# A change to a kernel

A Trainium2 kernel in Tile. Each change is traced through the code before it is run; then its result is given, and at the end why.

## The inputs

From the reference program:

~~~python
D_MODEL = 1024
BATCH = 1
SEQ = 512
DEPTH = 2
GRID_W = 64
CTX_LEN = 256
N_MIXERS = 3
Q_BLOCK = 128
ROPE_THETA = 10000.0
NORM_EPS = 1e-6
N_MOD = 6
MLA_HEADS = 8
MLA_Q_LORA = 512
MLA_KV_LORA = 256
MLA_NOPE = 128
MLA_ROPE = 64
MLA_V = 128
CONV_WIDTH = 3
CONV_DIM = D_MODEL
GQA_HEADS = 16
GQA_KV_HEADS = 8
GQA_HEAD_DIM = 128
MOE_GROUPS = 4
MOE_EXPERTS_PER_GROUP = 8
MOE_EXPERTS = MOE_GROUPS * MOE_EXPERTS_PER_GROUP
MOE_TOP_K = 2
MOE_FF = 512
MOE_BLOCK = 128
kernel_name = "hybrid_mla_conv_gqa_hier_moe_dit"
~~~

The reference program's inputs, by name, type and shape:

~~~text
x: float32 [1, 512, 1024]
c: float32 [1, 1024]
ctx: float32 [1, 256, 1024]
c_ctx: float32 [1024]
w_mod: float32 [2, 1024, 6144]
b_mod: float32 [2, 6144]
norm_mix_g: float32 [2, 1024]
norm_ffn_g: float32 [2, 1024]
mla_w_dq: float32 [1, 1024, 512]
mla_g_q: float32 [1, 512]
mla_w_uq: float32 [1, 512, 1536]
mla_w_dkv: float32 [1, 1024, 320]
mla_g_kv: float32 [1, 256]
mla_w_ukv: float32 [1, 256, 2048]
mla_w_o: float32 [1, 1024, 1024]
conv_w_in: float32 [1, 1024, 3072]
conv_w: float32 [1, 3, 1024]
conv_w_out: float32 [1, 1024, 1024]
gqa_w_qkv: float32 [0, 1024, 4096]
gqa_q_norm_g: float32 [0, 128]
gqa_k_norm_g: float32 [0, 128]
gqa_w_o: float32 [0, 2048, 1024]
moe_w_group: float32 [2, 1024, 4]
moe_b_group: float32 [2, 4]
moe_w_expert: float32 [2, 1024, 32]
moe_b_expert: float32 [2, 32]
moe_w_gate: float32 [2, 32, 1024, 512]
moe_w_up: float32 [2, 32, 1024, 512]
moe_w_down: float32 [2, 32, 512, 1024]
final_norm_g: float32 [1024]
~~~

## The kernel

This version passes the check below. Parts that the changes do not touch are left out, as marked.

~~~python
from contextlib import ExitStack
import numpy as np
import concourse.bass as bass
import concourse.tile as tile
from concourse import mybir
from concourse._compat import with_exitstack
F32 = mybir.dt.float32
F32R = mybir.dt.float32r
BF16 = mybir.dt.bfloat16
I32 = mybir.dt.int32
AF = mybir.ActivationFunctionType
ALU = mybir.AluOpType
AX = mybir.AxisListType.X
PSUM = bass.MemoryType.PSUM
P = 128
D = 1024
SEQ = 512
# ... lines 18 to 26 left out
EXPERTS = 32
GROUPS = 4
PER = 8
FF = 512
SLOTS = 64
# ... lines 32 to 34 left out
NTAB = 5
C_ID = 0
C_IOTA = C_ID + P
# ... lines 38 to 49 left out
def _constants():
# ... lines 51 to 62 left out
    for t in range(4):
        for a in range(2):
            at = t * 32 + a * half
            k[:, C_COST + at:C_COST + at + half] = cos[a, t * P:(t + 1) * P]
            k[:, C_SINT + at:C_SINT + at + half] = sin[a, t * P:(t + 1) * P]
# ... lines 68 to 74 left out
def backbone(ctx: ExitStack, tc: tile.TileContext, A, out):
    nc = tc.nc
    sync, act, dve, pool, pe = nc.sync, nc.scalar, nc.vector, nc.gpsimd, nc.tensor
    keep = ctx.enter_context(tc.tile_pool(name="keep", bufs=1))
# ... lines 79 to 87 left out
    def split(hi, lo, src, lo_engine=dve):
        act.copy(hi, src)
        lo_engine.tensor_sub(lo, src, hi.bitcast(F32))
# ... lines 91 to 103 left out
    for r in range(2):
        act.activation(cond[:, :, r], craw[:, r, :], AF.Silu)
# ... lines 106 to 124 left out
    ident = kc[:, C_ID:C_ID + P]
    iota = kc[:, C_IOTA:C_IOTA + SEQ]
# ... lines 127 to 133 left out
    R = keep.tile([P, 4, EXPERTS, NTAB], BF16, name="R")
    posm = keep.tile([P, 4, EXPERTS], F32, name="posm")
    novi = keep.tile([1, EXPERTS], I32, name="novi")
    wayi = keep.tile([1, EXPERTS], I32, name="wayi")
# ... lines 138 to 141 left out
    def mod_product(mps, mv, j, first, last):
        for i in range(4):
            pe.matmul(mps[32 * i:32 * i + 32, :], cond[:, j, :], mv[:, i // 2, i % 2],
                      start=first, stop=last, tile_position=(0, 32 * i))
    def mod_finish(psum, macc, l, g):
        nr = 2 if (l, g) == (0, 0) else 1
        tps = psum.tile([P, 4, P], F32, tag="s1", name=f"mtp{l}{g}")
        for q in range(4):
            pe.transpose(tps[:, q, :], macc[:, :, q], ident)
# ... lines 151 to 163 left out
    def mod_steps(psum, wacc, l, v, h, blk, by_pool):
# ... lines 165 to 169 left out
        def step(j):
            w, c = mv[j // 4][:, j % 4], lat[:, j:j + 1]
            if j == 0:
                act.activation(wacc, w, AF.Identity, scale=c)
            elif by_pool:
                if j % 2:
                    dve.tensor_scalar_mul(w, w, c)
                else:
                    act.activation(w, w, AF.Identity, scale=c)
# ... lines 179 to 181 left out
        def finish():
            ps = psum.tile([P, 8], F32, tag="s1", name=f"mps{l}{v}{h}")
            wv = wacc.rearrange("k (p j) -> k p j", j=8)
            hs = slice(64 * h, 64 * h + 64)
            for j in range(8):
                pe.matmul(ps[hs, j:j + 1], wv[:, :, j], ones[:, :1], start=True, stop=True, tile_position=(0, 64 * h))
# ... lines 188 to 191 left out
    def diag_rows(diag, col, engine=dve):
        engine.tensor_mul(diag.rearrange("k (p j) -> k p j", j=8),
                       ident.unsqueeze(2).to_broadcast([P, P, 8]),
# ... lines 195 to 208 left out
    def sq_sum(dst, src, width, junk):
        act.activation(junk[:, :width], src, AF.Square, accum_out=dst)
    def norms(srcs, junk):
# ... lines 212 to 217 left out
        def step(i):
            at = 10 * (i // 2) + i % 2
            sq_sum(nrm[:, at:at + 1], srcs[i], D, junk(i))
# ... lines 221 to 223 left out
    def keep_clock(psum, tag, n, name, after=None):
        ps = psum.tile([P, 512], F32, tag=tag, name=f"idle{name}")
        if after is not None:
            pe.matmul(ps[:, :P], ones, after, start=True, stop=True)
        for i in range(n):
            pe.matmul(ps, tri_b, tri_b.unsqueeze(1).to_broadcast([P, 4, P]), start=True, stop=True)
    def transposed(tp, src):
        v = src.rearrange("t (p j) -> t j p", j=8)
        for j in range(8):
            pe.transpose(tp[j // 4][:, j % 4, :], v[:, j, :], ident)
    STEPS = SEQ // SLOTS + 1
    gates = {(l, e, i): None for l in range(DEPTH) for e in range(EXPERTS) for i in range(4)}
    downs = {}
    def load_gates(l, n, big):
        e, h, w = n // 4, n % 4 // 2, ("moe_w_gate", "moe_w_up")[n % 2]
        if e < EXPERTS:
            b = (ozblk if n % 11 in (2, 3) else big)(f"gu{l}_{n}", F32).rearrange("p (j f) -> p j f", j=4)
            sync.dma_start(b, A[w][l, e].rearrange("(p j) f -> p j f", j=8)[:, 4 * h:4 * h + 4, :])
            gates[l, e, n % 4] = b
    def load_down(l, e):
        if e < EXPERTS:
            downs[l, e] = []
            for h in range(2):
                b = wblk(f"d{l}_{e}_{h}").rearrange("p (q f) -> p q f", q=2)
                sync.dma_start(b, A["moe_w_down"][l, e][256 * h:256 * h + 256].rearrange("(q p) f -> p q f", q=2))
                downs[l, e].append(b)
    def wo_half(w, nm, dh, rawblk, blk):
# ... lines 251 to 258 left out
        def make(kh, k):
# ... lines 260 to 262 left out
            s = slice(k * 512, (k + 1) * 512)
# ... lines 264 to 268 left out
    def out_projection(psum, sp, l, hi, lo, halves, x, big, within, per_tile, begun):
# ... lines 270 to 273 left out
        for dh in range(2):
            wh, wl = halves[dh]
            for t in range(4):
                ps, done = begun.get(n) or (psum.tile([P, 512], F32, tag="s1", name=f"op{l}{dh}{t}"), [])
                for k in range(len(done), 8):
                    s = slice(k % 4 * 512, (k % 4 + 1) * 512)
# ... lines 280 to 282 left out
                if n == len(begun) // 2:
                    for h in range(2):
                        gps = psum.tile([P, 512], F32, tag="s1", name=f"g1ps{l}{h}")
                        pe.matmul(gps, ones, diag[:, h * 512:(h + 1) * 512], start=True, stop=True)
                        act.copy(g1[:, h * 512:(h + 1) * 512], gps)
                    diag_rows(diag, mcol[:, l, 5, 0, :], pool)
                if n == 3:
                    gps = psum.tile([P, 512], F32, tag="s1", name=f"g2ps{l}")
                    for h in range(2):
                        pe.matmul(gps[64 * h:64 * h + 64, :], ones[:, :64], diag[:, h * 512:(h + 1) * 512],
                                  start=True, stop=True, tile_position=(0, 64 * h))
                    act.copy(diag[:, :512], gps)
# ... lines 295 to 304 left out
    def router_parts(psum, sp, l, x, big):
        NL = GROUPS + EXPERTS
# ... lines 307 to 318 left out
        tb = big(f"rtmp{l}")
        dve.memset(tb[:, :1], 0.0)
        fparts = [big(f"fp{l}{i}", BF16).rearrange("p (w f) -> p w f", w=4) for i in range(3)]
        def part(t, w):
            return (fparts[t][:, w] if t < 3 else fparts[w][:, 3]).rearrange("k (j p) -> k j p", j=8)
        def weights():
# ... lines 325 to 328 left out
            act.copy(dg[:NL, 0:1], ps[:NL, 0:1])
            dve.tensor_scalar_mul(dg[:NL], ident[:NL, :NL], dg[:NL, 0:1])
# ... lines 331 to 333 left out
        def shifts():
# ... lines 335 to 337 left out
            act.copy(shr, ps)
        def square(t):
            if t == 0:
                hold["xn"] = big(f"xn{l}").rearrange("p (b f) -> p b f", b=2)
                hold["fT"] = tb[:, D:].rearrange("p (j t) -> p j t", j=8)
# ... lines 343 to 347 left out
        def parts_of(t, w):
            v = hold["xn"][:, t % 2].rearrange("k (p j) -> k j p", j=8)
            act.copy(part(t, w), v)
            if w < 2:
                (dve if w and t < 2 else pool).tensor_sub(v, v, part(t, w))
# ... lines 353 to 355 left out
        def turned(t):
            tp, fT = hold[t], hold["fT"]
            act.copy(fT[:, :4], tp[0])
            dve.tensor_copy(fT[:, 4:], tp[1])
        def logits(t):
# ... lines 361 to 365 left out
            act.copy(lT[:NL], ps[:NL])
        def logits_turn(t):
            lT = hold["lT", t]
            pt = hold["pt", t] = psum.tile([P, NL], F32, tag="s1", name=f"lgt{l}{t}")
            pe.transpose(pt, lT[:NL], ident[:NL, :NL])
        def logits_out(t):
            dve.scalar_tensor_tensor(lg[:, t, :], hold["pt", t], hold["r", t], shr, op0=ALU.mult, op1=ALU.add)
        def exp_tables():
            act.activation(nrm[:, 31:], ones[:, :1], AF.Exp)
        def route():
            at = [0]
            def new(*shape):
                n = int(np.prod(shape))
                v = tb[:, at[0]:at[0] + n]
                at[0] += n
                if len(shape) == 2:
                    v = v.rearrange("p (a b) -> p a b", b=shape[1])
                elif len(shape) == 3:
# ... lines 384 to 406 left out
            keep_clock(psum, "s1", 18, f"a{l}")
            cmp = new(EXPERTS, STEPS)[:1]
            th, tw = new(STEPS)[:1], new(STEPS)[:1]
            dve.tensor_scalar(th, iota[:1, :STEPS], SLOTS / 2, SLOTS / 2, op0=ALU.mult, op1=ALU.add)
            dve.tensor_scalar(tw, iota[:1, :STEPS], float(SLOTS), -float(SLOTS), op0=ALU.mult, op1=ALU.add)
# ... lines 412 to 436 left out
            keep_clock(psum, "s1", 12, f"q{l}", q.rearrange("p a b -> p (a b)"))
            dve.tensor_reduce(k, q, axis=AX, op=ALU.min)
            dve.tensor_tensor(gh, ig, wide(gk, GROUPS), op=ALU.is_equal)
            dve.tensor_tensor(o[0], ie, wide(k, PER), op=ALU.is_equal)
# ... lines 441 to 446 left out
            dve.tensor_tensor(o[1], ie, wide(k, PER), op=ALU.is_equal)
            dve.tensor_add(q, o[0], o[1])
            asg = sp.tile([P, 4, EXPERTS], BF16, tag="asg", name=f"asg{l}")
            ghe = gh.unsqueeze(3).to_broadcast([P, 4, GROUPS, PER])
            dve.tensor_mul(asg.rearrange("p t (g e) -> p t g e", g=GROUPS), deep(q), ghe)
            pp = psum.tile([P, 4, EXPERTS], F32, tag="s1", name=f"pp{l}")
            for t in range(4):
                for u in range(t + 1):
                    pe.matmul(pp[:, t, :], tri_b if u == t else ones_b, asg[:, u, :], start=u == 0, stop=u == t)
            cp = psum.tile([1, EXPERTS], F32, tag="s1", name=f"cp{l}")
            for u in range(4):
                pe.matmul(cp, ones_b[:, :1], asg[:, u, :], start=u == 0, stop=u == 3)
            keep_clock(psum, "s1", 10, f"b{l}")
            dve.tensor_reduce(gk, gq, axis=AX, op=ALU.add)
            w = [new(4, GROUPS), new(4, GROUPS)]
            for i in range(2):
                dve.tensor_mul(q, ep, o[i])
                dve.tensor_reduce(w[i].rearrange("p t g -> p (t g)"), q, axis=AX, op=ALU.add)
            p1 = new(4, EXPERTS)
            dve.scalar_tensor_tensor(p1, pp, 1.0, asg, op0=ALU.add, op1=ALU.mult)
            dve.tensor_scalar_add(posm, p1, -1.0)
            cs = new(EXPERTS)[:1]
            act.copy(cs, cp)
            def rest():
                dve.tensor_tensor(cmp, cs.unsqueeze(2).to_broadcast([1, EXPERTS, STEPS]),
                                  th.unsqueeze(1).to_broadcast([1, EXPERTS, STEPS]), op=ALU.is_gt)
                dve.tensor_reduce(cs, cmp, axis=AX, op=ALU.add)
                dve.tensor_copy(novi, cs)
                dve.tensor_scalar_min(cs, cs, 4.0)
                dve.tensor_copy(wayi, cs)
                ws_ = new(4, GROUPS)
                dve.tensor_add(ws_, w[0], w[1])
                dve.reciprocal(ws_, ws_)
                dve.tensor_mul(ws_, ws_, gh)
                dve.tensor_mul(ws_, ws_, wide(gk, GROUPS))
                for i in range(2):
                    dve.tensor_mul(w[i], w[i], ws_)
                    dve.tensor_mul(o[i], o[i], wide(w[i].rearrange("p t g -> p (t g)"), PER))
                dve.tensor_add(q, o[0], o[1])
                left = q.rearrange("p (t g) e -> p t (g e)", g=GROUPS)
                for n in range(3):
                    dve.tensor_copy(R[:, :, :, 2 + n], left)
                    if n < 2:
                        dve.tensor_sub(left, left, R[:, :, :, 2 + n])
                act.activation(cs, cs, AF.Silu)
            return rest
        return square, root, scaled, parts_of, turn, turned, logits, logits_turn, logits_out, route, part, weights, shifts, exp_tables
    def moe(l, x, big, part, weights, gain, start, step, ahead=lambda i: None):
        with ExitStack() as st:
            psum = st.enter_context(tc.tile_pool(name=f"mps{l}", bufs=1, space=PSUM))
            mp = st.enter_context(tc.tile_pool(name=f"mp{l}", bufs=1))
            tA, tB = ozblk(f"mA{l}", F32), ozblk(f"mB{l}", F32)
# ... lines 499 to 505 stand in the diff
            tab = mp.tile([P, EXPERTS + 2, 2], F32, name=f"tab{l}")
            tabh = mp.tile([P, EXPERTS, 2], F32, name=f"tabh{l}")
            sel = mp.tile([P, 2], F32, name=f"sel{l}")
            NB = 2
            def onehot(pos, first, nb, tag):
                pt = mp.tile([P, 4, nb, SLOTS], BF16, tag=f"pt{nb}", bufs=nb, name=f"pt{l}_{tag}")
                dve.tensor_tensor(pt, pos.unsqueeze(3).to_broadcast([P, 4, nb, SLOTS]),
                                  iota[:, first:first + SLOTS].unsqueeze(1).unsqueeze(1).to_broadcast([P, 4, nb, SLOTS]),
                                  op=ALU.is_equal)
                return pt
            def table(pt, r, nb, c0, tag, n=SLOTS):
                tb = psum.tile([P, nb, NTAB], F32, tag="xt", name=f"tb{l}_{tag}")
                for i in range(nb):
                    for t in range(4):
                        for h in range(P // n):
                            pe.matmul(tb[n * h:n * h + n, i, :], pt[:, t, i, :n], r[:, t, i, :],
                                      start=t == 0, stop=t == 3, tile_position=(0, n * h))
                cc = slice(c0, c0 + nb)
# ... lines 524 to 570 stand in the diff
            def weighted(y, tw, onehots=True, lo_engine=pool):
                dve.scalar_tensor_tensor(ys, y, tw[:, 1:2], g2, op0=ALU.mult, op1=ALU.mult)
                y0, y1 = yst[:, 0], yst[:, 1]
                act.copy(y0[:64], ys[:64])
                act.copy(y1[64:], ys[64:])
# ... lines 576 to 582 stand in the diff
                    cps = psum.tile([P, 512], F32, tag="c", bufs=3, name=f"c{l}_{tag}_{n}")
                    pe.matmul(cps, ohs[:, t * P:(t + 1) * P], yst[:, h], start=True, stop=True)
                    xs = x[t][:, 512 * h:512 * h + 512]
                    dve.tensor_add(xs, xs, cps)
            def block(e, pos, first, tag):
                pt = onehot(pos, first, 1, tag)
                xr = psum.tile([P, 512], F32, tag="xt", name=f"xr{l}_{tag}")
                for t in range(4):
                    for w in range(3):
                        for h in range(2):
                            pe.matmul(xr[64 * h:64 * h + 64, :], pt[:, t, 0, :], part(t, w)[:, 4 * h:4 * h + 4, :],
                                      start=t == 0 and w == 0, stop=t == 3 and w == 2, tile_position=(0, 64 * h))
                act.copy(ys, xr)
                table(pt, R[:, :, e:e + 1, :], 1, EXPERTS, tag)
                tx = psum.tile([P, 4, 2, SLOTS], F32, tag="ht", name=f"tx{l}_{tag}")
                for j in range(4):
                    pe.transpose(tx[:, j], ys[:, j * P:(j + 1) * P], ident)
                for j in range(4):
                    for h in range(2):
                        k = 4 * h + j
                        act.activation(xTo[:, k, :], tx[:, j, h], AF.Identity,
                                       bias=mcol[:, l, 3, 0, k:k + 1], scale=mcol[:, l, 4, 0, k:k + 1])
                slo, hTo = ys[:, :256], ys[:, 256:]
                for q in range(2):
                    c = slice(q * P, (q + 1) * P)
                    gu = psum.tile([P, 2, P], F32, tag="o" if q == 0 else "c", bufs=1 if q == 0 else 3, name=f"gu{l}_{tag}{q}")
                    for j in range(8):
                        j = 4 * (j % 2) + j // 2
                        for s in range(2):
                            for h in range(2):
                                pe.matmul(gu[64 * h:64 * h + 64, s], xTo[:, j, :],
                                          gates[l, e, j // 4 * 2 + s][:, j % 4, 256 * h + q * P:256 * h + (q + 1) * P],
                                          start=j == 0 and s == 0, stop=j == 7 and s == 1, tile_position=(0, 64 * h))
                    act.activation(slo[:, c], gu[:, 0], AF.Silu)
                    dve.tensor_mul(slo[:, c], slo[:, c], gu[:, 1])
                y = psum.tile([P, 512], F32, tag="ht", name=f"y{l}_{tag}")
                dve.tensor_scalar(ohs, iota, tab[:, EXPERTS, 0:1], None, op0=ALU.is_equal)
                for q in range(2):
                    c = slice(q * P, (q + 1) * P)
                    tp = psum.tile([P, P], F32, tag="xt", name=f"htp{l}_{tag}{q}")
                    pe.transpose(tp, slo[:, c], ident)
                    act.copy(hTo[:, c], tp)
                    for k in (q, q + 2):
                        for h in range(2):
                            pe.matmul(y[64 * h:64 * h + 64, :], hTo[:, q * P + k // 2 * 64:q * P + k // 2 * 64 + 64],
                                      downs[l, e][k // 2][:, k % 2, 512 * h:512 * h + 512],
                                      start=k == 0, stop=k == 3, tile_position=(0, 64 * h))
                y0, y1 = yst[:, 0], yst[:, 1]
                cs = [slice(q * 256, (q + 1) * 256) for q in range(2)]
                for c in cs:
                    dve.scalar_tensor_tensor(ys[:, c], y[:, c], tab[:, EXPERTS, 1:2], g2[:, c], op0=ALU.mult, op1=ALU.mult)
                    act.copy(y0[:64, c], ys[:64, c])
                    act.copy(y1[64:, c], ys[64:, c])
                for c in cs:
                    dve.tensor_sub(y0[64:, c], ys[:64, c], y0[:64, c].bitcast(F32))
                    dve.tensor_sub(y1[:64, c], ys[64:, c], y1[64:, c].bitcast(F32))
                for q, c in enumerate(cs):
                    for t in range(4):
                        cps = psum.tile([P, 2, 256], F32, tag="c", bufs=3, name=f"c{l}_{tag}_{t}{q}")
                        for h in range(2):
                            pe.matmul(cps[:, h], ohs[:, t * P:(t + 1) * P], yst[:, h, c], start=True, stop=True)
                        xs = x[t].rearrange("k (h f) -> k h f", h=2)[:, :, c]
                        dve.tensor_add(xs, xs, cps)
# ... lines 646 to 653 stand in the diff
            def tables(b):
                es = slice(b * NB, (b + 1) * NB)
                pts[b] = onehot(posm[:, :, es], 0, NB, f"b{b}")
                def rest(n=0):
                    table(pts[b], R[:, :, es, :], NB, b * NB, f"b{b}n{n}")
                    for g in range(4):
                        dve.tensor_copy(tabh[32 * g:32 * g + 32, es], tab[64 * (g // 2):64 * (g // 2) + 32, es])
                return rest
            act.copy(g2, gain)
# ... lines 663 to 669 stand in the diff
            rest1 = tables(1)
            def ahead_of(e):
                b, j0 = e // NB + 1, 4 * (e % NB)
                if e == 0:
                    b, js, lists = 0, (range(4), range(4, 8)), range(1, 2)
                elif e == 1:
# ... lines 676 to 756 stand in the diff
            way = way_of(0)
            for e in range(EXPERTS):
                b = e // NB
# ... lines 760 to 778 stand in the diff
                weighted(y, sel, True, dve if e == EXPERTS - 1 else pool)
                if e == EXPERTS - 1:
                    start()
                    ahead(2)
                    for t in range(4):
                        combine((2 * t, 2 * t + 1), e)
                        if l == 0:
                            keep_clock(psum, "o", 2, f"c{l}{t}")
                        if t:
                            step(t - 1)
                    step(3)
                    if l == 0:
                        keep_clock(psum, "o", 8, f"d{l}")
                for n in range(4 * e + 11, 4 * e + 15):
                    load_gates(l, n, big)
                if e + 3 < EXPERTS - 1:
                    load_down(l, e + 3)
                elif e == EXPERTS - 3:
                    load_down(l, EXPERTS - 1)
                if EXPERTS - 3 <= e < EXPERTS - 1:
                    ahead(e - EXPERTS + 3)
    QW = NOPE + ROPE
    KW = KVL + ROPE
    scale = float(QW ** -0.5)
    class _PS:
        def __init__(self, singles, doubles=None):
            self.singles, self.doubles, self.n = list(singles), doubles, 0
        def tile(self, shape, dt, tag, name):
            if tag == "s2":
                return self.doubles.tile(shape, dt, tag=tag, name=name, bufs=1)
            at = self.n % sum(b for _, b in self.singles)
            self.n += 1
            for p, bufs in self.singles:
                if at < bufs:
                    return p.tile(shape, dt, tag=tag, name=name, bufs=bufs)
                at -= bufs
    st_ps, st_s2 = ExitStack(), ExitStack()
    singles = st_ps.enter_context(tc.tile_pool(name="ps0", bufs=1, space=PSUM))
    ps0 = _PS([(singles, 6)], st_s2.enter_context(tc.tile_pool(name="ps0d", bufs=1, space=PSUM)))
    ckT = [kv.tile([P, 2, NKEY], F32R, name=f"ckT{i}") for i in range(2)]
    kA = kv.tile([P, NKEY], F32R, name="kA")
    kB = kv.tile([P, NKEY], F32R, name="kB")
    kq = kv.tile([P, C_ALL - C_START], F32, name="kq")
    rq = kv.tile([P, 2, 4], F32, name="rq")
    cqT = [xblk(f"cqT{i}", F32R).rearrange("p (j t) -> p j t", j=4) for i in range(2)]
    raws, uq, ukv = {}, {}, {}
    def load_pair(hp):
        a, b = wblk(f"wu{hp}")[:, :8 * QW], wblk(f"wk{hp}")[:, :1024]
# ... lines 827 to 841 left out
    def split_kv(hp):
        b = raws[hp][1]
        kvS = wblk(f"kvS{hp}", F32R)
        for j in range(2):
            s = slice(j * 512, (j + 1) * 512)
            split(kvS[:, s], kvS[:, 1024 + j * 512:1024 + (j + 1) * 512], b[:, s], pool if hp else dve)
        ukv[hp] = kvS.rearrange("p (w j h s c) -> p w j h s c", w=2, j=2, h=2, s=2)
    with st_c:
# ... lines 850 to 880 left out
        dve.tensor_copy(R[:, :, :, 0], kc[:, C_PIDX:C_PIDX + 1].unsqueeze(1).to_broadcast([P, 4, EXPERTS]))
        dve.tensor_copy(R[:, :, :, 1], kc[:, C_TIDX:C_TIDX + 4].unsqueeze(2).to_broadcast([P, 4, EXPERTS]))
        xsrc = x0 + [cx[:, 0], cx[:, 1]]
        xss, xr, xtp = [], [], []
# ... lines 885 to 887 left out
        def x_root(i):
            xr.append(rstd_of(sp, xss[i], 1, D, f"xr{i}"))
        def x_turn(i):
            v = xsrc[i].rearrange("t (p j) -> t j p", j=8)
            xtp.append([ps0.tile([P, 4, P], F32, tag="s1", name=f"xtp{i}{h}") for h in range(2)])
            for j in range(8):
                pe.transpose(xtp[i][j // 4][:, j % 4, :], v[:, j, :], ident)
        def x_turned(i):
            for h, eng in ((0, act.copy), (1, dve.tensor_copy)):
                dst = xTl[:, :, i * P:(i + 1) * P] if i < 4 else xTc[:, :, (i - 4) * P:(i - 3) * P]
                eng(dst[:, 4 * h:4 * h + 4], xtp[i][h])
# ... lines 899 to 901 left out
        for i in range(6):
# ... lines 903 to 906 left out
            dve.tensor_scalar_mul(xsrc[i], xsrc[i], xr[i])
# ... lines 908 to 937 left out
        def ckv_mm(t, j):
            if t < 2:
                a, b = aHc[:, j, t * P:(t + 1) * P], aLc[:, j, t * P:(t + 1) * P]
            else:
                u = slice((t - 2) * P, (t - 1) * P)
# ... lines 943 to 946 left out
        def ckv_norm(ts_):
            ss = sp.tile([P, 2], F32, tag="ss2", bufs=2, name=f"ckss{ts_[0]}")
            for i, t in enumerate(ts_):
# ... lines 950 to 952 left out
            for i, t in enumerate(ts_):
# ... lines 954 to 956 left out
        def k_rope(t, o):
# ... lines 958 to 960 left out
            else:
                v = o[:, KVL:].rearrange("t (a h i) -> t a h i", a=2, h=2)
                at = (t - 2) * 32
                ct = ks[:, C_COST - C_KEEP + at:C_COST - C_KEEP + at + 32].rearrange("t (a i) -> t a i", a=2)
                sn = ks[:, C_SINT - C_KEEP + at:C_SINT - C_KEEP + at + 32].rearrange("t (a i) -> t a i", a=2)
# ... lines 966 to 974 left out
        def ckv_T(t):
            tp = ps0.tile([P, 2, 2 * P], F32, tag="s1", name=f"cktp{t}")
            for i in range(2):
                for j in range(2):
                    pe.transpose(tp[:, j, i * P:(i + 1) * P], ckn[t + i][:, j * P:(j + 1) * P], ident)
            ts_ = slice(t * P, (t + 2) * P)
            return ckT[0][:, :, ts_], ckT[1][:, :, ts_], tp
# ... lines 982 to 997 left out
        def cq_mm(m, j):
            ms = slice(m * P, (m + 1) * P)
# ... lines 1000 to 1002 left out
        def cq_evac(m):
            act.activation(cqT[0][:, m, :], cq[m], AF.Identity, scale=gq[:, m:m + 1])
# ... lines 1005 to 1031 left out
        for m in range(4):
# ... lines 1033 to 1037 left out
            elif m == 2:
# ... lines 1039 to 1042 left out
        for t in range(6):
            pe.transpose(kps[:, t * P:(t + 1) * P], kpe[:, t].rearrange("t c i -> t (c i)"), ident)
        act.copy(kA[:64], kps[:64, :NKEY])
        act.copy(kB[64:], kps[64:, :NKEY])
# ... lines 1047 to 1055 left out
    with tc.tile_pool(name="att", bufs=1) as sp:
# ... lines 1057 to 1060 left out
        small = posm.rearrange("p t e -> p (t e)")
# ... lines 1062 to 1066 left out
        def late(copy, rest):
            if copy is not None:
                lates[0].append(copy)
# ... lines 1070 to 1074 left out
        def q_nope(h):
# ... lines 1076 to 1080 left out
            late(lambda: act.copy(q[:, 0], ps), lambda: dve.tensor_sub(q[:, 1], ps, q[:, 0].bitcast(F32)))
        def q_rope(hp):
# ... lines 1083 to 1092 left out
            late(lambda: act.copy(rr[:, 0], ps), rest)
# ... lines 1094 to 1102 left out
        def q_planes(hp, rt):
            q = sp.tile([P, 3, SEQ], F32R, tag="qr", bufs=2, name=f"qr{hp}")
            act.copy(q[:64, 0], rt[:64])
            act.copy(q[64:, 1], rt[64:])
            act.copy(q[64:, 0], rt[:64])
            act.copy(q[:64, 1], rt[64:])
# ... lines 1109 to 1111 left out
        def values(hp, n):
# ... lines 1113 to 1116 left out
            ps = ps0.tile([P, 2, 2, P], F32, tag="s1", name=f"v{hp}_{n}")
            for i in range(2):
                tt = slice((2 * n + i) * P, (2 * n + i + 1) * P)
                for j in range(2):
                    mm3(ps[:, i], ckT[0][:, j, tt], ckT[1][:, j, tt], kvS[:, 0, j, :, 1, :], kvS[:, 1, j, :, 1, :], j == 0, j == 1)
            ns = slice(2 * n, 2 * n + 2)
            vs = [vS[2 * hp + h] for h in range(2)]
            def copies():
                for h in range(2):
                    act.copy(vs[h][:, 0, ns], ps[:, :, h])
            def rest():
                for h in range(2):
                    dve.tensor_sub(vs[h][:, 1, ns], ps[:, :, h], vs[h][:, 0, ns].bitcast(F32))
            late(copies, rest)
        def keys(h):
            kvS = ukv[h // 2]
            kT[h] = sp.tile([P, 2, NKEY], F32R, tag="kT", bufs=2, name=f"kT{h}")
            for lo_, hi_ in ((0, 512), (512, NKEY)):
# ... lines 1135 to 1139 left out
                late(lambda kh=kh, kps=kps: act.copy(kh, kps),
                     lambda kh=kh, kl=kl, kps=kps: dve.tensor_sub(kl, kps, kh.bitcast(F32)))
        cols = (slice(0, 512), slice(512, NKEY))
        prob, pT = {}, {}
        def scores(u):
            h, qt = u // 4, u % 4
            qs = slice(qt * P, (qt + 1) * P)
            hs = slice(64 * (h % 2), 64 * (h % 2) + 64)
# ... lines 1148 to 1153 left out
            for n, (lt, rt) in enumerate(ops):
# ... lines 1155 to 1172 left out
        def prob_T(u):
# ... lines 1174 to 1176 left out
            qq = slice(u % 2 * P, (u % 2 + 1) * P)
            out_ = []
            for k3 in range(2):
                tp = ps0.tile([P, 3, P], F32, tag="s1", name=f"ptp{u}{k3}")
                for k in range(3):
                    pe.transpose(tp[:, k, :], p[:, (3 * k3 + k) * P:(3 * k3 + k + 1) * P], ident)
                t = pT[u // 2][k3]
                out_.append((t[:, 0, :, qq], t[:, 1, :, qq], tp))
            return out_
        avs = {}
        def attend(f, part):
            h = f // 2
            if part == 0:
                avs[f] = ps0.tile([P, 256], F32, tag="s1", name=f"av{f}")
            av = avs[f]
            for k in range(3 * part, 3 * part + 3):
                t = pT[f][part]
                mm3(av, vS[h][:, 0, k, :], vS[h][:, 1, k, :], t[:, 0, k % 3, :], t[:, 1, k % 3, :], k == 0, k == 5)
            if part == 0:
# ... lines 1196 to 1198 left out
            hf = slice(f % 2 * 256, (f % 2 + 1) * 256)
# ... lines 1200 to 1228 left out
        def early(t, ks_):
# ... lines 1230 to 1232 left out
            for k in ks_:
                s = slice(k % 4 * 512, (k % 4 + 1) * 512)
# ... lines 1235 to 1237 left out
        waccs = (wacc, iota)
# ... lines 1239 to 1241 left out
        halves = [mod_steps(ps0, waccs[i % 2], *lv, i % 2, mod_blk(i), True)
                  for i, lv in enumerate((l, v) for l, v in [(0, v) for v in range(2, 6)] + [(1, v) for v in range(2)]
                                         for _ in range(2))]
# ... lines 1245 to 1294 left out
    ps0 = _PS([(singles, 6), (st_ps.enter_context(tc.tile_pool(name="psb", bufs=1, space=PSUM)), 2)])
    sync.dma_start(iota, A["consts"][:, C_IOTA:C_IOTA + SEQ])
# ... lines 1297 to 1299 left out
    def finish_mixer(psum, sp, l, hi, lo, w, first_half, x, second=None, begun={}):
# ... lines 1301 to 1303 left out
        _, steps1, h1, l1 = second
        (square, root, scaled, parts_of, turn, turned, logits, logits_turn, logits_out, route, part, weights,
# ... lines 1306 to 1359 left out
        return part, rest, gain
    with tc.tile_pool(name="sm0", bufs=1) as sp:
        part, rest, gain = finish_mixer(ps0, sp, 0, lambda k: oT[k // 2][:, 0, k % 2, :], lambda k: oT[k // 2][:, 1, k % 2, :],
# ... lines 1363 to 1384 left out
    moe(0, x1, big, part, rest, gain, start, step, ahead)
    with tc.tile_pool(name="ps1", bufs=1, space=PSUM) as psum_:
        ps1 = _PS([(psum_, 8)])
        with tc.tile_pool(name="sm1", bufs=1) as sp:
# ... lines 1389 to 1393 left out
            def scaling(i):
                nd[i] = sp.tile([P, P], F32, tag="nd", bufs=4, name=f"nd{i}")
                dve.tensor_scalar_mul(nd[i], ident, ry[i])
# ... lines 1397 to 1402 left out
            def turned(q):
                ts = slice(2 * q * P, (2 * q + 2) * P)
                for k in range(4):
                    for j in (2 * k, 2 * k + 1):
                        o, sc, sh = xT1[j // 4][:, j % 4, ts], mcol[:, 1, 1, 0, j:j + 1], mcol[:, 1, 0, 0, j:j + 1]
                        if k % 2 == 0:
                            act.activation(o, tps[q][k][:, j % 2, :], AF.Identity, bias=sh, scale=sc)
                        else:
                            dve.tensor_scalar(o, tps[q][k][:, j % 2, :], sc, sh, op0=ALU.mult, op1=ALU.add)
                    if k % 2:
                        for m in (k - 1, k):
                            js = slice(2 * m % 4, 2 * m % 4 + 2)
                            split(aH[m // 2][:, js, ts], aL[m // 2][:, js, ts], xT1[m // 2][:, js, ts], dve if m % 2 else pool)
# ... lines 1416 to 1433 left out
            for mm in range(8):
# ... lines 1435 to 1443 left out
                def product(s, j, ts=slice(0, SEQ)):
                    w = ws_parts[mm, s]
                    mm3(cps[s][:, ts], w[:, 0, j], w[:, 1, j], aH[j // 4][:, j % 4, ts], aL[j // 4][:, j % 4, ts],
                        j == 0, j == 7)
                if mm == 0:
                    for q in range(2):
                        for j in range(8):
                            for s in (1, 2, 0):
                                product(s, j, slice(2 * q * P, (2 * q + 2) * P))
# ... lines 1453 to 1471 left out
                act.copy(z, cps[1])
# ... lines 1473 to 1482 left out
        with tc.tile_pool(name="sm1b", bufs=1) as sp:
            part, rest, gain = finish_mixer(ps1, sp, 1, lambda k: zT[k // 2][:, 0, k % 2, :], lambda k: zT[k // 2][:, 1, k % 2, :],
# ... lines 1485 to 1496 left out
    moe(1, x1, big, part, rest, gain, begin, step_out)
    last()
    for t in range(4):
        o = ob[t // 2][:, t % 2]
        if t < 3:
            act.activation(o, o, AF.Identity, scale=ro[t])
# ... lines 1503 to 1509 left out
def kernel(**inputs):
# ... lines 1511 to 1521 left out
    outs = [nc.dram_tensor(f"out_{i}_dram", s, mybir.dt.from_np(np.dtype(d)), kind="ExternalOutput").ap()
            for i, (s, d) in enumerate(_OUTS)]
# ... lines 1524 to 1528 left out
~~~

## The check

Each version is built for the chip and then run in the instruction-level simulator with its race detector on. The run must end, and the outputs must be finite and agree with the reference within bounds. A version can fail by a data race, a semaphore race, a deadlock, NaN or inf, wrong values, a read of memory that it has not written, or a refusal by the build. The simulator fills memory that was never written with NaN and refuses most reads of bytes that still belong to an earlier tile. Tile gives a tile its slot at its first write; tiles of one tag take their slots in the order in which the code first writes them, while other ready work may be reordered; a deadlock over slots is found when the kernel is built. The race detector takes semaphore waits and drains, with what follows from them, as order. Queue order serves between TensorE's matmuls and transposes, except in the row-tile case below; on another engine it does not order a compute instruction's write after an earlier compute instruction's read, whatever the distance. It also counts as data races, when nothing orders them, two engines on one PSUM bank and 32-partition quadrant, reads included; two matmuls from different row tiles of one tiling mode into one bank and quadrant; and two Pool instructions in which different Q7 cores both read or both write the same 16 partitions, the cores being counted from each operand's start partition. A wait on an engine's compute instruction covers its earlier compute instructions. Most reads of SBUF or PSUM bytes last written under another tensor's name are refused, padding included.

## Change 1, to the kernel above

~~~diff
--- before.py
+++ after.py
@@ -499,7 +499,7 @@
             xTs = [tA[:, i * 1024:(i + 1) * 1024].rearrange("p (j s) -> p j s", j=8) for i in range(2)]
             yst = mp.tile([P, 2, 512], F32R, name=f"yst{l}")
             ohs = mp.tile([P, 512], F32R, name=f"ohs{l}")
-            sl, hT = tB[:, :256], tB[:, 256:512]
+            hT = tB[:, :256]
             g2 = tB[:, 512:1024]
             xTo = tB[:, 1024:1536].rearrange("p (j s) -> p j s", s=SLOTS)
             ys = tB[:, 1536:2048]
@@ -524,47 +524,49 @@
                 dve.tensor_reduce(tab[:, cc, 0], tb[:, :, 0:2], axis=AX, op=ALU.add)
                 dve.tensor_scalar_add(tab[:, cc, 0], tab[:, cc, 0], 4096.0)
                 dve.tensor_reduce(tab[:, cc, 1], tb[:, :, 2:5], axis=AX, op=ALU.add)
-            def fetch(pt, dst, js, tag, evac=True, bank="xt", lists=range(NB)):
+            def fetch(pt, dst, js, tag, bank="xt", lists=range(NB)):
                 ns = slice(lists[0] * SLOTS, (lists[-1] + 1) * SLOTS)
                 xt = psum.tile([P, len(js), ns.stop - ns.start], F32, tag=bank, name=f"xt{l}_{tag}_{js[0]}")
-                for t in range(4):
-                    for w in range(3):
-                        for j in js:
-                            pe.matmul(xt[:, j - js[0], :], part(t, w)[:, j, :], pt[:, t].rearrange("p i s -> p (i s)")[:, ns],
-                                      start=j == js[0] and t == 0 and w == 0, stop=j == js[-1] and t == 3 and w == 2)
+                def products(ts=range(4)):
+                    for t in ts:
+                        for w in range(3):
+                            for j in js:
+                                pe.matmul(xt[:, j - js[0], :], part(t, w)[:, j, :], pt[:, t].rearrange("p i s -> p (i s)")[:, ns],
+                                          start=j == js[0] and t == 0 and w == 0, stop=j == js[-1] and t == 3 and w == 2)
                 def out_():
                     for j in js:
                         act.activation(dst[:, j, ns], xt[:, j - js[0], :], AF.Identity,
                                        bias=mcol[:, l, 3, 0, j:j + 1], scale=mcol[:, l, 4, 0, j:j + 1])
-                if not evac:
-                    return out_
-                out_()
-            def gate_up(xT, e, n, gu, between, sl=sl):
-                c = FF * n // P
+                return products, out_
+            def gate_up(xT, e, n, gu, between):
+                c = FF * n // SLOTS
                 for j in range(8):
                     for s in range(2):
                         w = gates[l, e, j // 4 * 2 + s]
-                        for h in range(P // n):
-                            pe.matmul(gu[n * h:n * h + n, s, :], xT[:, j, :n], w[:, j % 4, c * h:c * h + c],
-                                      start=j == 0 and s == 0, stop=j == 7 and s == 1, tile_position=(0, n * h))
+                        for h in range(SLOTS // n):
+                            at = 64 * s + n * h
+                            pe.matmul(gu[at:at + n, :c], xT[:, j, :n], w[:, j % 4, c * h:c * h + c],
+                                      start=j == 0, stop=j == 7, tile_position=(0, at))
                     if j in between:
                         between[j]()
-                act.activation(sl[:, :c], gu[:, 0, :], AF.Silu)
-                dve.tensor_mul(sl[:, :c], sl[:, :c], gu[:, 1, :])
-            def h_T(n, tag, sl=sl, hT=hT):
-                c = FF * n // P
-                tp = psum.tile([P, 256], F32, tag="ht", name=f"htp{l}_{tag}")[:, :c]
-                for q in range(c // P):
-                    pe.transpose(tp[:, q * P:(q + 1) * P], sl[:, q * P:(q + 1) * P], ident)
-                act.copy(hT[:, :c], tp)
-            def down(e, n, y, hT=hT):
+                for i in range(2):
+                    cs = slice(i * c // 2, (i + 1) * c // 2)
+                    act.activation(ys[:64, cs], gu[:64, cs], AF.Silu)
+                    dve.tensor_mul(ys[:64, cs], ys[:64, cs], gu[64:, cs])
+            def h_T(n, tag):
+                nb = 4 * n // SLOTS
+                tp = psum.tile([P, 256], F32, tag="ht", name=f"htp{l}_{tag}")[:, :64 * nb]
+                for q in range(nb):
+                    pe.transpose(tp[:, q * 64:(q + 1) * 64], ys[:64, q * P:(q + 1) * P], ident[:64, :64])
+                act.copy(hT[:, :64 * nb], tp)
+            def down(e, n, y):
                 d = downs[l, e]
                 for i in range(2):
                     for k in ((i, i + 2) if n == SLOTS else (i,)):
                         for h in range(2):
                             for u in (range(1) if n == SLOTS else range(2)):
                                 at = 64 * h + n * u
-                                s = k % 2 * P + k // 2 * 64 if n == SLOTS else n * (2 * u + k)
+                                s = k * 64 if n == SLOTS else k * 64 + u * n
                                 r = k // 2 if n == SLOTS else u
                                 pe.matmul(y[at:at + n, :], hT[:, s:s + n], d[r][:, k % 2, 512 * h:512 * h + 512],
                                           start=k == 0, stop=k == (3 if n == SLOTS else 1), tile_position=(0, at))
@@ -576,7 +578,7 @@
                 if onehots:
                     dve.tensor_scalar(ohs, iota, tw[:, 0:1], None, op0=ALU.is_equal)
                 lo_engine.tensor_sub(y0[64:], ys[:64], y0[:64].bitcast(F32))
-                lo_engine.tensor_sub(y1[:64], ys[64:], y1[64:].bitcast(F32))
+                dve.tensor_sub(y1[:64], ys[64:], y1[64:].bitcast(F32))
             def combine(ns, tag):
                 for n in ns:
                     t, h = n // 2, n % 2
@@ -646,8 +648,8 @@
             def further(e):
                 nv = nc.values_load(novi[0:1, e:e + 1], min_val=0, max_val=STEPS)
                 po = mp.tile([P, 4, 1], F32, tag="po", name=f"po{l}_{e}")
-                dve.tensor_scalar_add(po, posm[:, :, e:e + 1], -float(2 * SLOTS))
-                with tc.For_i(4, nv, 1):
+                dve.tensor_scalar_add(po, posm[:, :, e:e + 1], -float(SLOTS))
+                with tc.For_i(3, nv, 1):
                     dve.tensor_scalar_add(po, po, -float(SLOTS))
                     block(e, po, 0, f"q{e}")
             pts = {}
@@ -663,7 +665,8 @@
             load_gates(l, 9, big)
             rest = tables(0)
             for h in range(2):
-                fetch(pts[0], xTs[0], range(4 * h, 4 * h + 4), "b0", bank="xt" if h else "o", lists=range(1))
+                for f in fetch(pts[0], xTs[0], range(4 * h, 4 * h + 4), "b0", bank="xt" if h else "o", lists=range(1)):
+                    f()
             weights()
             keep_clock(psum, "gu", 0, f"e{l}")
             load_gates(l, 10, big)
@@ -676,81 +679,64 @@
                     js, lists = (range(4), range(4, 8)), range(NB)
                 else:
                     js, lists = (range(j0, j0 + 4),), range(NB)
-                if b < EXPERTS // NB:
-                    for k, j in enumerate(js):
-                        fetch(pts[b], xTs[b % 2], j, f"b{b}", bank=("xt", "o")[k], lists=lists)
-            def expert(e, n, y):
+                if b == EXPERTS // NB:
+                    return (lambda: None,) * 2
+                for k, j in enumerate(js):
+                    products, out_ = fetch(pts[b], xTs[b % 2], j, f"b{b}", bank=("o", "xt")[k - len(js)], lists=lists)
+                    if k < len(js) - 1:
+                        products()
+                        out_()
+                products(range(3))
+                return lambda: products(range(3, 4)), out_
+            def expert(e, n, y, left, out_):
                 b, i = e // NB, e % NB
                 between = {}
                 if e:
-                    between[5] = lambda: combine(range(3), f"{e - 1}n{n}")
-                gu = psum.tile([P, 2, 256], F32, tag="gu", name=f"gu{l}_{e}_{n}")[:, :, :FF * n // P]
+                    between[4] = lambda: combine(range(4, 6), f"{e - 1}n{n}")
+                gu = psum.tile([P, 512], F32, tag="gu", name=f"gu{l}_{e}_{n}")
                 gate_up(xTs[b % 2][:, :, SLOTS * i:SLOTS * i + SLOTS], e, n, gu, between)
                 dve.tensor_copy(sel, (tab if n == SLOTS else tabh)[:, e])
+                left()
                 if e:
-                    combine(range(3, 7), f"{e - 1}n{n}")
+                    combine(range(6, 8), f"{e - 1}n{n}")
                 else:
-                    keep_clock(psum, "o", 6, f"g{l}{n}")
+                    keep_clock(psum, "o", 3, f"g{l}{n}")
                 h_T(n, f"{e}n{n}")
-                if e:
-                    combine(range(7, 8), f"{e - 1}n{n}")
+                out_()
                 down(e, n, y)
-            def expert_more(e, y, blocks):
+            def expert_more(e, y, n, left, out_, tag):
                 b, i = e // NB, e % NB
-                tag = f"{e}v{len(blocks)}{blocks[-1][1]}"
-                xos = (xTo, tB[:, :512].rearrange("p (j s) -> p j s", s=SLOTS))
-                slo, hTo = ys[:, :256], ys[:, 256:]
-                pto = {}
-                def start_block(k):
-                    pto[k] = onehot(posm[:, :, e:e + 1], blocks[k][0], 1, f"o{tag}{k}")
-                def fetch_block(k):
-                    n = blocks[k][1]
+                pto = onehot(posm[:, :, e:e + 1], SLOTS, 1, f"o{tag}")
+                def fetch_more():
                     for h, bank in enumerate(("o", "ht")):
-                        xt = psum.tile([P, 4, n], F32, tag=bank, name=f"xo{l}_{tag}{k}{h}")
+                        xt = psum.tile([P, 4, n], F32, tag=bank, name=f"xo{l}_{tag}{h}")
                         for t in range(4):
                             for w in range(3):
                                 for j in range(4):
-                                    pe.matmul(xt[:, j], part(t, w)[:, 4 * h + j, :], pto[k][:, t, 0, :n],
+                                    pe.matmul(xt[:, j], part(t, w)[:, 4 * h + j, :], pto[:, t, 0, :n],
                                               start=j == 0 and t == 0 and w == 0, stop=j == 3 and t == 3 and w == 2)
                         for j in range(4):
                             m = 4 * h + j
-                            act.activation(xos[k][:, m, :n], xt[:, j], AF.Identity,
+                            act.activation(xTo[:, m, :n], xt[:, j], AF.Identity,
                                            bias=mcol[:, l, 3, 0, m:m + 1], scale=mcol[:, l, 4, 0, m:m + 1])
-                    table(pto[k], R[:, :, e:e + 1, :], 1, EXPERTS + k, f"o{tag}{k}", n)
-                def gates_of(k, between, *out_):
-                    n = blocks[k][1] if k < len(blocks) else SLOTS
-                    x_ = xos[k] if k < len(blocks) else xTs[b % 2][:, :, SLOTS * i:SLOTS * i + SLOTS]
-                    gu = psum.tile([P, 2, 256], F32, tag=("gu", "o")[k % 2], name=f"gu{l}_{tag}{k}")[:, :, :FF * n // P]
-                    gate_up(x_, e, n, gu, between, *out_)
-                def end_of(k):
-                    n = blocks[k][1]
-                    def down_():
-                        dve.tensor_scalar(ohs, iota, tab[:, EXPERTS + k, 0:1], None, op0=ALU.is_equal)
-                        yo = psum.tile([P, 512], F32, tag="xt", name=f"yo{l}_{tag}{k}")
-                        down(e, n, yo, hTo)
-                        weighted(yo, tab[:, EXPERTS + k], False, dve)
-                    return {1: lambda: h_T(n, f"{tag}{k}", slo, hTo), 3: down_,
-                            6: lambda: combine(range(2), f"{tag}{k}")}
-                start_block(0)
-                fetch_block(0)
-                between = {}
-                if e:
-                    for m, ns in ((1, (0, 3)), (3, (3, 6)), (5, (6, 8))):
-                        between[m] = lambda ns=ns: combine(range(*ns), f"{e - 1}o{tag}")
-                for k in range(len(blocks)):
-                    if k + 1 < len(blocks):
-                        start_block(k + 1)
-                        between[4] = lambda k=k: fetch_block(k + 1)
-                    gates_of(k, between, slo)
-                    between = end_of(k)
-                    if k:
-                        combine(range(2, 5), f"{tag}{k - 1}")
-                        between[2] = lambda k=k: combine(range(5, 8), f"{tag}{k - 1}")
-                gates_of(len(blocks), between)
+                    table(pto, R[:, :, e:e + 1, :], 1, EXPERTS, f"o{tag}", n)
+                left()
+                out_()
+                fetch_more()
+                gu = psum.tile([P, 512], F32, tag="gu", name=f"guo{l}_{tag}")
+                gate_up(xTo, e, n, gu, {4: lambda: combine(range(4, 8), f"{e - 1}o{tag}")} if e else {})
+                def down_():
+                    dve.tensor_scalar(ohs, iota, tab[:, EXPERTS, 0:1], None, op0=ALU.is_equal)
+                    yo = psum.tile([P, 512], F32, tag="xt", name=f"yo{l}_{tag}")
+                    down(e, n, yo)
+                    weighted(yo, tab[:, EXPERTS], False, dve)
+                gu = psum.tile([P, 512], F32, tag="o", name=f"gu{l}_{tag}")
+                gate_up(xTs[b % 2][:, :, SLOTS * i:SLOTS * i + SLOTS], e, SLOTS, gu,
+                        {1: lambda: h_T(n, f"{tag}"), 3: down_, 6: lambda: combine(range(2), f"{tag}")})
                 dve.tensor_copy(sel, tab[:, e])
-                combine(range(2, 5), f"{tag}{len(blocks) - 1}")
+                combine(range(2, 5), f"{tag}")
                 h_T(SLOTS, f"{tag}p")
-                combine(range(5, 8), f"{tag}{len(blocks) - 1}")
+                combine(range(5, 8), f"{tag}")
                 down(e, SLOTS, y)
             def way_of(e):
                 return nc.values_load(wayi[0:1, e:e + 1], min_val=0, max_val=4)
@@ -760,19 +746,21 @@
                 tc.switch_hint({g: way for g in mybir.ALL_ENGINES}, 5, f"way{l}_{e}")
                 if e == 0:
                     rest()
-                ahead_of(e)
+                left, out_ = ahead_of(e)
+                if e:
+                    combine(range(4), f"{e - 1}")
                 y = psum.tile([P, 512], F32, tag="y", name=f"y{l}_{e}")
                 after = tables(b + 2) if e % 2 and b + 2 < EXPERTS // NB else lambda: None
+                if e + 1 < EXPERTS:
+                    next_way = way_of(e + 1)
                 for arm in tc.Switch(way, 5, hint=f"way{l}_{e}"):
                     if arm < 2:
-                        expert(e, (SLOTS // 2, SLOTS)[arm], y)
-                    elif arm < 4:
-                        expert_more(e, y, ((SLOTS, (SLOTS // 2, SLOTS)[arm - 2]),))
+                        expert(e, (SLOTS // 2, SLOTS)[arm], y, left, out_)
                     else:
-                        expert_more(e, y, ((2 * SLOTS, SLOTS), (SLOTS, SLOTS)))
+                        expert_more(e, y, SLOTS // 2 if arm == 2 else SLOTS, left, out_, f"{e}v{arm}")
+                    if arm == 4:
                         further(e)
-                if e + 1 < EXPERTS:
-                    way = way_of(e + 1)
+                way = next_way
                 if e == 0:
                     rest1()
                 after()
~~~

### Trace

1. The diff, hunk by hunk.
- `sl` is dropped; `hT` moves to `tB[:, :256]`.
- `fetch` returns `products, out_`; the `xt` tile is written later than its tile() call.
- `gate_up`: `gu` becomes [P, 512], gate on partitions 0-63, up on 64-127; Silu and product go to `ys[:64]`.
- `h_T` transposes [64,128] pieces of `ys`; `down` has new `s` offsets.
- `weighted`: the second subtraction always runs on DVE.
- `further`: the offset is -SLOTS and the loop starts at 3.
- `ahead_of` leaves `products(range(3, 4))` and `out_` to the Switch arms, on tag "xt".
- `expert` and `expert_more` call `left` and `out_`; one overflow block; new `combine` ranges (tag "c").
- Main loop: `combine(range(4))` and `way_of(e + 1)` move before the Switch.

2. `gate_up`, n=64: c = 512·64/64 = 512, one h, `at` = 0 for s=0 and 64 for s=1. Each matmul writes 512 fp32 columns, one bank. For n=32: c=256, `at` = 0, 32, 64, 96. Does a second `start=j == 0` clear another group's bits? The Trainium skill, PSUM, states that a first matmul clears the bank only on the quadrants it writes, and here each (s, h) group owns its own quadrants. All are column tiles of row 0, so no row-tile pair arises.

3. `dve.tensor_mul(ys[:64, cs], ys[:64, cs], gu[64:, cs])` has one SBUF input at partition 0 and one PSUM input at partition 64. The Trainium skill, VectorE, restricts two SBUF inputs with different start partitions; only one input here is SBUF, and only one is PSUM. The ACT read `gu[:64]` covers quadrants 0-1 and the DVE read `gu[64:]` quadrants 2-3, so they do not collide. For n=32, partition 32h+slot holds gate chunk h and partition 64+32h+slot the matching up chunk; the pairing is right.

4. `h_T` and `down`, n=64: nb=4. Transpose q takes ff columns 128q..128q+127 to `hT[:, 64q:64q+64]`, with identity [64,64] matching K=64. `load_down` uses "(q p)", so `d[k // 2][:, k % 2]` is rows 128k+p, and `s = k * 64` picks block k. The k order is 0, 2, 1, 3, so start and stop fall first and last. For n=32: nb=2, `hT` column 64q+32u+slot holds ff 256u+128q+p; `s = k * 64 + u * n` meets `d[u][:, k]`, rows 256u+128k+p. `hT` is written by `act.copy(hT[:, :64 * nb], tp)` over the 256 or 128 columns read.

5. `ys` now holds the hidden values as well as the weighted output. In `expert`, `weighted(e-1)` reads `ys` into `yst` in program order before the Silu; `combine` reads `ohs` and `yst`, not `ys`. Order: Silu, `h_T`, then `weighted` after the Switch. These are ordinary tile accesses that Tile orders with semaphores.

6. `expert_more`: the first `gate_up` writes `ys[:64, :c]`. In the second, `between[1]` transposes it, `between[3]` runs `down` and `weighted(yo, ...)`, which overwrites `ys` and splits it into `yst`. Does the main block's Silu destroy that? It comes after j=7, when both `sub` lines have consumed `ys`. `combine(range(2), tag)` at j=6 and ranges 2-5, 5-8 read `yst`. `hT` is rewritten by `h_T(SLOTS, ...)` only after `down(e, n, yo)` has read it. The previous expert's `combine(range(4, 8))` sits in the first `gate_up`, before `down_` rewrites `ohs` and `yst`.

7. `combine` coverage for e-1: 0-3 before the Switch, then 4-5 and 6-7 in `expert`, or 4-7 in `expert_more`. Each of the eight pieces is added once. For e=31 the tail calls all eight itself.

8. Overflow counts: `th` = 32, 64, 96, 128, 192, 256, ..., and nv counts thresholds below the token count. Count 65-96 gives nv=2, arm 2, n=32 at slots 64-95; 97-128 gives arm 3. Count 129-160 gives nv=4, arm 4, which covers slots 0-127. `For_i(3, 4, 1)` makes one trip, `po` = pos-64-64, slots 128-191. Count 300: thresholds up to 256 give nv=6, three trips, slots up to 319. Slots past the count have all-zero one-hots, weight 0, and add zero. The `4096.0` offset predates the change; its counterpart lines are left out.

9. The deferred fetch. The bank index `k - len(js)` gives "o" for k=0 and "xt" for k=1 with two groups, and "xt" with one. The branch for e=1 is partly left out. With `lists=range(NB)` the tile is [P,4,128] fp32, 2048 bytes, one bank. `products(range(3))` opens the group with start at t=0, w=0, j=js[0]; `left` closes it. Does another start clear bank "xt" in between? `gu`, `cps` and the idle tile use tags "gu", "c", "o", and live tiles have separate banks. At e=30 and 31, b=16 equals `EXPERTS // NB`, so both closures are empty.

10. Slot life of "xt", bufs=1. The tile is first written before the Switch and last read by `out_()` inside each arm. In `expert` no other "xt" tile is written. In `expert_more`, `left()` and `out_()` come first; then `fetch_more` calls `table`, whose `tb = psum.tile(..., tag="xt")` needs the same slot, followed by `yo` and `block`'s `xr` and `tp`. The earlier tile belongs to the code outside the Switch and is read in all five arms. Tile generates one release per tile, depending on all accessors, and schedules a conditional block as one unit that outside instructions cannot enter. The release of `xt` therefore follows the whole Switch, while `tb` in arm 2 needs the slot inside it. Before the change, `fetch` read `xt` out fully ahead of the Switch, so the slot was free on entry; that margin is removed.

11. The cycle, e=0: `xt0_b0_4` holds the slot; arm 2's `tb0_o0v2` waits for its release; the release waits for the readers in arms 3 and 4 and the end of the Switch; the Switch cannot end without `tb`. All arms are traced at build, so the token counts do not matter. The Switch's own release handling is not printed; a release placed per arm would open the cycle, since within each arm `out_()` precedes `table`.

12. Remaining places. At e=0, `rest()` writes its "xt" table before `ahead_of`, and `rest1()` writes its own after the Switch, as does `after()` at odd e up to 27. `out_` at e=0 writes `xTs[0]` columns 64-127 while expert 0 reads 0-63; for odd e it writes `xTs[b % 2]` of the next batch, not the one in use. Tags "xt", "o", "gu", "ht", "y" and three "c" still make eight banks. `next_way` reads `wayi`, written in `weights()` before the loop.

13. Weighing. Indices, flags and operands in steps 2 to 9 close. The one open fault is the single "xt" slot, held across the Switch and demanded again inside arms 2-4. It would be met at build, before any run. The forecast is a slot deadlock; if releases are per arm, the version likely passes.

Verdict before the run: it deadlocks (chance of passing: 42 in 100).

### Result

The version deadlocked.

~~~text
DeadlockException: Deadlock detected!
Tile tb0_o0v2_4468 (needed by I-4469, InstMatmult from kernel.py::521) is waiting for a slot of tag 'xt' of pool 'mps0' (bufs=1); all of that tag's slots are held by xt0_b0_4_4165.
If the tiles on a line above must be live at the same time, raise bufs= for their tag or give some of them another tag.
  line 1512, in kernel: with tile.TileContext(nc) as tc:
~~~

## Trying a fix

Steps 10 and 11 found it: xt0_b0_4_4165 keeps the only "xt" slot across the Switch, while tb0_o0v2_4468, written by I-4469 at kernel.py::521, demands it in arm 2. The yo, xr and htp tiles repeat the demand; "gu" is free at each of those points.

~~~diff
--- before.py
+++ after.py
@@ -514,6 +514,6 @@
                                   op=ALU.is_equal)
                 return pt
-            def table(pt, r, nb, c0, tag, n=SLOTS):
-                tb = psum.tile([P, nb, NTAB], F32, tag="xt", name=f"tb{l}_{tag}")
+            def table(pt, r, nb, c0, tag, n=SLOTS, bank="xt"):
+                tb = psum.tile([P, nb, NTAB], F32, tag=bank, name=f"tb{l}_{tag}")
                 for i in range(nb):
                     for t in range(4):
@@ -589,5 +589,5 @@
             def block(e, pos, first, tag):
                 pt = onehot(pos, first, 1, tag)
-                xr = psum.tile([P, 512], F32, tag="xt", name=f"xr{l}_{tag}")
+                xr = psum.tile([P, 512], F32, tag="gu", name=f"xr{l}_{tag}")
                 for t in range(4):
                     for w in range(3):
@@ -596,5 +596,5 @@
                                       start=t == 0 and w == 0, stop=t == 3 and w == 2, tile_position=(0, 64 * h))
                 act.copy(ys, xr)
-                table(pt, R[:, :, e:e + 1, :], 1, EXPERTS, tag)
+                table(pt, R[:, :, e:e + 1, :], 1, EXPERTS, tag, bank="gu")
                 tx = psum.tile([P, 4, 2, SLOTS], F32, tag="ht", name=f"tx{l}_{tag}")
                 for j in range(4):
@@ -622,5 +622,5 @@
                 for q in range(2):
                     c = slice(q * P, (q + 1) * P)
-                    tp = psum.tile([P, P], F32, tag="xt", name=f"htp{l}_{tag}{q}")
+                    tp = psum.tile([P, P], F32, tag="gu", name=f"htp{l}_{tag}{q}")
                     pe.transpose(tp, slo[:, c], ident)
                     act.copy(hTo[:, c], tp)
@@ -720,5 +720,5 @@
                             act.activation(xTo[:, m, :n], xt[:, j], AF.Identity,
                                            bias=mcol[:, l, 3, 0, m:m + 1], scale=mcol[:, l, 4, 0, m:m + 1])
-                    table(pto, R[:, :, e:e + 1, :], 1, EXPERTS, f"o{tag}", n)
+                    table(pto, R[:, :, e:e + 1, :], 1, EXPERTS, f"o{tag}", n, "gu")
                 left()
                 out_()
@@ -728,5 +728,5 @@
                 def down_():
                     dve.tensor_scalar(ohs, iota, tab[:, EXPERTS, 0:1], None, op0=ALU.is_equal)
-                    yo = psum.tile([P, 512], F32, tag="xt", name=f"yo{l}_{tag}")
+                    yo = psum.tile([P, 512], F32, tag="gu", name=f"yo{l}_{tag}")
                     down(e, n, yo)
                     weighted(yo, tab[:, EXPERTS], False, dve)
~~~

No arm first-writes an "xt" tile any more, so the deferred fetch may hold that slot until the Switch ends. Inside an arm the "gu" users follow one another: table, guo, yo, then xr, table and htp in the loop, each read out before the next is written. The bank total stays eight. The remaining risk is a fault that the deadlock hid, such as the early way_of load or a race over ys. Chance of passing: 77 in 100.

The patched version passed the check.

The pass confirms that moving the in-arm requests off "xt" removes the deadlock and that no second fault shows under the check; the patched version was not run on a chip. It cures the fault for the check and keeps the deferred fetch. Given up: `guo` now shares one slot with the `table` tile before it, so its matmuls wait for that tile's reductions. The hunks in `block` were not tested alone.

## Why change 1 failed

The rule comes from the message: the slot is still held although `left()` and `out_()` precede `table` in that arm. A tile written before `tc.Switch` and read in its arms keeps its slot inside an arm; likely its release follows the whole Switch. Before the change, `fetch` ran `out_()` itself ahead of the Switch, so the same in-arm "xt" lines found the slot free.

On a chip. The build stops while the instructions are being ordered, so no program exists and nothing reaches a chip.

The trace in hindsight. Steps 10 and 11 decided it: they named the tile that holds the slot and the one that waits, and step 10 also listed `yo`, `xr` and `tp`, which the patched version moves too. One remark is false: step 9 calls the branch for e=1 partly left out, but its one line, `js, lists = (range(4), range(4, 8)), range(NB)`, is printed in the diff. This did not touch the verdict. Step 10's placement of the release after the whole Switch was inferred, as step 11 admitted; the message settles only that the slot is not freed after `out_()` within arm 2. Step 8 (the `4096.0` counterpart) and step 12 (`wayi` written in `weights()`) rested on left-out lines.

To carry over. When a change leaves a pool tile written before a `tc.Switch` and read inside its arms, list every tile of the same tag that is first written inside any arm, helpers included, and compare with bufs. With bufs=1, one such request deadlocks the build even if the arm's own last read comes first.
